# A change to a kernel

A Trainium2 kernel in raw Bass. Each change is traced through the code before it is run; then its result is given, and at the end why.

## The inputs

From the reference program:

~~~python
D_MODEL = 1024
BATCH = 1
SEQ = 2048
DEPTH = 1
GRID_W = 64
CTX_LEN = 256
N_BRANCH = 4
BR_W = D_MODEL // 4
HEAD_DIM = 64
N_HEADS = BR_W // HEAD_DIM
CHUNK = 128
NA_ROWS = 8
NA_COLS = 16
LORA_W = 64
LORA_A = 64
RW_IN = 3 * BR_W + LORA_W + LORA_A
POOL_WINDOWS = (2, 4, 8, 16)
EPS = 1e-6
GN_EPS = 64e-5
IN_COLS = 10 * BR_W + RW_IN + N_BRANCH * D_MODEL
SEGMENTS = (("gm_u", BR_W), ("gm_v", BR_W), ("gm_g", BR_W),
            ("na_q", BR_W), ("na_k", BR_W), ("na_v", BR_W), ("na_g", BR_W),
            ("rw_in", RW_IN), ("rw_g", BR_W),
            ("pl_p", BR_W), ("pl_g", BR_W),
            ("merge", N_BRANCH * D_MODEL))
kernel_name = "hybrid_gmlp_natten_rwkv7_pool_dit"
_drawn_inputs = setup_inputs
def setup_inputs(seed: int = 0) -> dict:
    key = jax.random.key(seed)
    ks = jax.random.split(key, 32)
    f32 = jnp.float32
    def nrm(k, shape, s):
        return jax.random.normal(k, shape, f32) * s
    L, D, H, N = DEPTH, D_MODEL, N_HEADS, HEAD_DIM
    return {
        "x": nrm(ks[0], (BATCH, SEQ, D), 1.0),
        "c": nrm(ks[1], (BATCH, D), 1.0),
        "ctx": nrm(ks[2], (BATCH, CTX_LEN, D), 1.0),
        "c_ctx": nrm(ks[3], (D,), 1.0),
        "ada_w": nrm(ks[4], (L, D, 3 * D), 0.5 * D ** -0.5),
        "ada_b": nrm(ks[5], (L, 3 * D), 0.02),
        "norm_g": 1.0 + nrm(ks[6], (L, D), 0.05),
        "w_in": nrm(ks[7], (L, D, IN_COLS), D ** -0.5),
        "gm_ln_g": 1.0 + nrm(ks[8], (L, H, N), 0.05),
        "gm_ln_b": nrm(ks[9], (L, H, N), 0.02),
        "gm_ws": nrm(ks[10], (L, H, CHUNK, CHUNK), CHUNK ** -0.5),
        "gm_bs": 1.0 + nrm(ks[11], (L, H, CHUNK), 0.05),
        "na_rpb": nrm(ks[12], (L, H, 2 * NA_ROWS - 1, 2 * NA_COLS - 1), 0.1),
        "rw_mu": jax.random.uniform(ks[13], (L, RW_IN), f32, 0.0, 1.0),
        "rw_w0": jax.random.uniform(ks[14], (L, 2, BR_W), f32, -6.0, -1.0),
        "rw_w2": nrm(ks[15], (L, 2, LORA_W, BR_W), 0.1),
        "rw_a0": nrm(ks[16], (L, 2, BR_W), 0.1),
        "rw_a2": nrm(ks[17], (L, 2, LORA_A, BR_W), 0.1),
        "rw_kk": 0.85 + nrm(ks[18], (L, BR_W), 0.05),
        "rw_ka": 1.0 + nrm(ks[19], (L, BR_W), 0.05),
        "rw_rk": nrm(ks[20], (L, H, N), 0.1),
        "rw_gn_g": 1.0 + nrm(ks[21], (L, BR_W), 0.05),
        "rw_gn_b": nrm(ks[22], (L, BR_W), 0.02),
        "pl_w": nrm(ks[23], (L, H, N, N), N ** -0.5),
        "pl_scale": 1.0 + nrm(ks[24], (L, BR_W), 0.1),
        "w_br": nrm(ks[25], (L, N_BRANCH, BR_W, D), BR_W ** -0.5),
        "w_out": nrm(ks[26], (L, D, D), D ** -0.5),
        "final_g": 1.0 + nrm(ks[27], (D,), 0.05),
    }
def setup_inputs(seed=0):
    import zlib
    import numpy as np
    out = dict(_drawn_inputs(seed))
    spreads = {}
    factors = {'ctx': 3.475,
     'c_ctx': 2.74,
     'ada_b': 3.502,
     'norm_g': 3.258,
     'gm_ln_g': 22.473,
     'gm_ln_b': 50.59,
     'gm_bs': 21.47,
     'na_rpb': 200.0,
     'rw_w2': 6.31,
     'rw_a0': 8.0,
     'rw_kk': 199.707,
     'rw_ka': 4.63,
     'rw_gn_g': 51.897,
     'rw_gn_b': 200.0,
     'pl_scale': 16.559}
    for name, (base, spread) in spreads.items():
        noise = np.random.default_rng([zlib.crc32(name.encode()), seed]).standard_normal(out[name].shape)
        drawn = base * np.exp(spread * noise) if base else spread * noise
        out[name] = __import__('jax').numpy.asarray(drawn.astype(out[name].dtype))
    for name, factor in factors.items():
        out[name] = (out[name] * factor).astype(out[name].dtype)
    return out
~~~

## The kernel

This version passes the check below. Parts that the changes do not touch are left out, as marked.

~~~python
import numpy as np
import concourse.bass as bass
from concourse import mybir
from contextlib import ExitStack
F32 = mybir.dt.float32
F32R = mybir.dt.float32r
ALU = mybir.AluOpType
ACT = mybir.ActivationFunctionType
AX = mybir.AxisListType
P = 128
D = 1024
KT = D // P
CTX = 256
SEQ = 2048
NT = CTX + SEQ
BLK = 512
NB = SEQ // BLK
BR = 256
CH = 64
# ... lines 20 to 29 left out
class Signal:
# ... lines 31 to 34 left out
    def mark(self, ins, inc=1):
        ins.then_inc(self.sem, inc)
# ... lines 37 to 41 left out
def front_stage(nc, t, s):
# ... lines 43 to 51 left out
    with ExitStack() as ctx:
# ... lines 53 to 64 left out
        ch, cl = sb("h_ctx_hi", [P, 3, 4, CTX], F32R), sb("h_ctx_lo", [P, 3, 4, CTX], F32R)
# ... lines 66 to 68 left out
        part = xr[:, 0:2, :].rearrange("p a (b t) -> p (a b) t", t=BLK)
        zc = part[:, 3, :].rearrange("p (c t) -> p c t", c=2)
        late, t2 = xr[:, 2, :], xr[:, 2:4, :].rearrange("p a (b t) -> p (a b) t", t=BLK)
        rows = zs[:, 1, :]
        ps = ctx.enter_context(nc.psum_tensor("proj_ps", [P, 8, BLK], F32))
# ... lines 74 to 92 left out
        V, A, T, G = nc.vector, nc.scalar, nc.tensor, nc.gpsimd
# ... lines 94 to 102 left out
        def _(sp):
            def load_raw(q, at):
                k = slice(0, 4) if q in (A11, A21) else slice(4, 8)
# ... lines 106 to 215 left out
        def _(pool):
            G.memset(s["ones"][:], 1.0).then_inc(ones_ready, 1)
            pool.wait_ge(ones_ready, 1)
            G.affine_select(out=s["ident"][:], in_=s["ones"][:], compare_op=ALU.is_equal, fill=0.0,
                            base=0, pattern=[[-1, P]], channel_multiplier=1).then_inc(ident_ready, 1)
        @block.scalar
        def _(act):
# ... lines 223 to 341 left out
            for i in range(2):
                A.copy(ch[:, i, :, :], craw[:, 4 * i:4 * i + 4, :]).then_inc(c_hi, 1)
# ... lines 344 to 346 left out
            A.copy(ch[:, 2, :, :], craw[:, 0:4, :]).then_inc(c_hi, 1)
# ... lines 348 to 370 left out
        def _(dve):
# ... lines 372 to 389 left out
            def sum_w(turn, n):
# ... lines 391 to 394 left out
                elif n == 1:
                    dve.wait_ge(w_sum, turn * 4 + 1)
                    V.tensor_tensor(raw[:, A11, :, :], raw[:, A21, :, :], raw[:, A11, :, :], ALU.subtract).then_inc(w_sum, 1)
                elif n == 2:
# ... lines 399 to 404 left out
            def evict(turn, n):
                q = {2: Z11, 4: Z22, 5: Z21, 6: Z12}.get(n)
                to = part[:, {0: 0, 1: 1, 3: 2}[n], :] if q is None else zs[:, q, :]
# ... lines 408 to 417 left out
                V.tensor_tensor(to, ps[:, BANK[n], :], part[:, {1: 0, 3: 0, 4: 2, 5: 0, 6: 1}[n], :], ALU.add).then_inc(ev, 1)
# ... lines 419 to 439 left out
            def single(half):
# ... lines 441 to 443 left out
                V.tensor_copy(part[:, 0, :], ps[:, 0, :]).then_inc(ev, 1)
# ... lines 445 to 453 left out
                V.tensor_tensor(zs[:, Z12, :], ps[:, 2, :], part[:, 0, :], ALU.add).then_inc(ev, 4)
# ... lines 455 to 600 left out
            def split_ctx(i):
                dve.wait_ge(c_hi, i + 1)
                V.tensor_tensor(cl[:, i, :, :], craw[:, 4 * (i % 2):4 * (i % 2) + 4, :], ch[:, i, :, :].bitcast(F32), ALU.subtract).then_inc(c_lo, 1)
# ... lines 604 to 616 left out
        def _(pe):
# ... lines 618 to 622 left out
            def mm(out, i, hi, lo, o, first):
                for k in range(4):
                    T.matmul(out, wh[:, i, k, :], hi[:, o, k, :], start=(first and k == 0), stop=False, skip_group_check=not first)
                    T.matmul(out, wh[:, i, k, :], lo[:, o, k, :], start=False, stop=False, skip_group_check=not first)
                    last = T.matmul(out, wl[:, i, k, :], hi[:, o, k, :], start=False, stop=(k == 3), skip_group_check=not first)
                return last
            def product(turn, i, fresh=None, c=None):
# ... lines 630 to 640 left out
                last = mm(ps[:, BANK[i], :], i, hh, hl, i, STARTS[i])
                if c is not None and i in (0, 2, 4, 5):
# ... lines 643 to 646 left out
                    last = mm(ps[:, 3 if i < 4 else 4, 0:CTX], i, ch, cl, {0: 0, 2: 1, 4: 0, 5: 2}[i], i in (0, 4))
# ... lines 648 to 656 left out
            def single(half):
# ... lines 658 to 660 left out
                mm(ps[:, 2, :], 0, hh, hl, T1, True)
                mm(ps[:, 0, :], 0, hh, hl, B11, True).then_inc(p_done, 2)
                mm(ps[:, 2, :], 2, hh, hl, B22, False)
                pe.wait_ge(ev, turn * 7 + 1)
                mm(ps[:, 0, :], 2, hh, hl, B21, False).then_inc(p_done, 5)
# ... lines 666 to 704 left out
class Results:
    def __init__(self, ctx, nc, name, results):
        self.sem = ctx.enter_context(nc.semaphore(name))
        self.at = {r: n + 1 for n, r in enumerate(results)}
# ... lines 709 to 711 left out
    def done(self, ins, result):
        assert self.names[self.n % self.each] == result, (self.names[self.n % self.each], result)
        self.n += 1
        ins.then_inc(self.sem, 1)
    def after(self, eng, turn, result):
        eng.wait_ge(self.sem, turn * self.each + self.at[result])
# ... lines 718 to 720 left out
    def own(self, eng, turn, ins, result):
        self.done(ins, result)
        self.after(eng, turn, result)
class Turns:
    def __init__(self, ctx, nc, name, results, each=None, first=0, leaves_out=((), ())):
        self.sem = ctx.enter_context(nc.semaphore(name))
        self.each, self.first = each or len(results), first
        self.at = {r: n + 1 for n, r in enumerate(results)}
        assert len(self.at) == len(results) <= self.each
        self.made = [[r for r in results if r not in leaves_out[d]] for d in range(2)]
        self.adds, self.n = [], [0, 0]
        for d in range(2):
            ends = [self.at[r] - 1 for r in self.made[d][1:]] + [self.each + self.at[self.made[1 - d][0]] - 1]
            self.adds.append({r: e - self.at[r] + 1 for r, e in zip(self.made[d], ends)})
    def done(self, ins, d, *results):
        for result in results:
            want = self.made[d][self.n[d] % len(self.made[d])]
            assert want == result, (want, result)
            self.n[d] += 1
        ins.then_inc(self.sem, sum(self.adds[d][result] for result in results))
    def after(self, eng, unit, result, back=0):
        k = (self.first - back) * self.each + self.at[result]
        if isinstance(unit, tuple):
            n, d = unit
            eng.wait_ge(self.sem, n * (2 * self.each) + (d * self.each + k))
        else:
            eng.wait_ge(self.sem, unit + (k - self.each))
    def own(self, eng, unit, ins, result):
        self.done(ins, unit[1], result)
        self.after(eng, unit, result)
NC_ALL = NT // CH
RB = 256
LEVELS = (1, 2, 4, 8, 16, 32)
DECAY = -float(np.exp(-0.5))
def recurrence_local_stage(nc, t, s, chain):
    with ExitStack() as ctx:
# ... lines 757 to 765 left out
        nx, ny, nt, rx = sb("kk_norm_sq", [P, 8]), sb("kk_norm_inv", [P, 8]), sb("kk_norm_step", [P, 8]), sb("kk_norm_rows", [P, 8, CH])
        AR, Rk = sb("a_r_hat", [P, 2, 2, RB]), sb("r_hat_kept", [P, 2, 2, RB])
        Bh, Kh = sb("b_hat", [P, 2, RB]), sb("k_hat", [P, 2, RB])
        Vt = sb("v_rows", [P, 2, 2 * P])
        Bt, Kt = sb("b_rows", [P, 2, 2 * P]), sb("k_rows", [P, 2, 2 * P])
        MB, MR, MK = sb("m_b", [P, 2, 2, 2, CH]), sb("m_r", [P, 2, 2, 2, CH]), sb("m_k", [P, 2, 2, 2, 2, CH])
        X0 = sb("inv_first", [P, 2, 2, 2, CH])
        X, Z, G = (sb(n, [P, 2, 2, 2, CH]) for n in ("inv", "inv_t", "inv_g"))
        WI, W = sb("w_in_rows", [P, 2, 2, 2, P]), sb("w_rows", [P, 2, 2, 2, P])
# ... lines 775 to 786 left out
        ps = ctx.enter_context(nc.psum_tensor("rw_ps", [P, 8, BLK], F32))
# ... lines 788 to 793 left out
        prep_v = Turns(ctx, nc, "prep_vector", [f"mix{j}" for j in mixes] + ["lw", "L", "Lx", "inc", "ksq"] + newton
                       + ["kd", "kds", "bt", "kk", "R", "kka", "A", "K", "B", "bonus"], U,
                       leaves_out=(("Lx", "inc", "kds", "bt", "bonus"), block_v))
        prep_a = Turns(ctx, nc, "prep_scalar", [f"scaled{j}" for j in mixes]
                       + ["th", "tw0", "tw1", "kkr0", "kkr1", "ta0", "ta1", "u0", "u1", "rrk0", "rrk1", "EI", "EN", "tot"], U,
                       leaves_out=((), block_a))
        main_v = Turns(ctx, nc, "main_vector", ["G1.", "P0.", "Q0.", "P1.", "Q1.", "MK.", "G2.", "G3.", "G4.", "G5.", "Ya0.", "Gs0.", "Ya1.", "Gs1."],
                       U, first=1, leaves_out=(("Ya0.", "Ya1."), ()))
        main_a = Turns(ctx, nc, "main_scalar", ["X1.", "Z1.", "X2.", "Z2.", "Bt.", "X3.", "Z3.", "Kt.", "V.", "X4.", "Z4.", "At.", "MV.", "Z5.",
                                                "W0.", "W1.", "Y0.", "Y1."], U, first=1, leaves_out=((), ("V.", "Y0.", "Y1.")))
# ... lines 804 to 811 stand in the diff
        Pst, Qst, tot = chain["P"], chain["Q"], chain["tot"]
        block = ctx.enter_context(nc.Block())
        row = lambda a: a.rearrange("l (m p) -> p (l m)", p=P)
        NBLK = NT // RB
        first_block = lambda n: isinstance(n, int) and n == 0
        def units(eng, prologue, unit):
# ... lines 818 to 820 left out
            with hinted_loop(nc, eng, 1, NBLK - 1) as n:
                unit(n, 0, (n, 1))
                unit(n, 1, (n + 1, 0))
            unit(NBLK - 1, 0, (NBLK - 1, 1))
            unit(NBLK - 1, 1, None)
        @block.sync
        def _(sp):
            def load(n):
                if not first_block(n):
                    sp.wait_ge(nbr_set, n)
                    prep_a.after(sp, (n - 1, 0), "scaled5")
                c0 = 0 if first_block(n) else n * RB + 1
# ... lines 833 to 858 left out
            with hinted_loop(nc, sp, 1, NBLK - 2) as n:
                turn(n, True)
            turn(NBLK - 2, False)
            turn(NBLK - 1, False)
            sp.wait_ge(g_stored, 16 * 2 * NBLK)
            sp.wait_ge(y_stored, 16 * NBLK)
            sp.wait_ge(b_stored, 16 * NBLK)
            sp.wait_ge(pad_out, 16)
        @block.gpsimd
        def _(pool):
            def neighbours(n):
                pool.wait_ge(z_in, n * 16 + 16)
                if not first_block(n):
                    prep_v.after(pool, (n - 1, 0), "mix5")
                nc.gpsimd.tensor_tensor(nbr[:], zin[:, :, 0:RB], zin[:, :, 2:RB + 2], ALU.add).then_inc(nbr_set, 1)
            def prologue():
                nc.gpsimd.memset(pad[:], 0.0).then_inc(pad_set, 1)
                one = s["ones"]
                for h in range(2):
                    rows = slice(h * CH, (h + 1) * CH)
                    masks.step(pool, nc.gpsimd.affine_select(out=i64[rows, :], in_=one[rows, 0:CH], compare_op=ALU.is_equal, fill=0.0, base=0,
                                                             pattern=[[-1, CH]], channel_multiplier=1))
                for h in range(2):
                    rows = slice(h * CH, (h + 1) * CH)
# ... lines 883 to 890 left out
                for v, b in enumerate(LEVELS):
                    n = CH // (2 * b)
                    view = lambda m: m.rearrange("p (n h b) -> p n h b", h=2, b=b)
                    for d in range(2):
                        for h in range(2):
                            rows = slice(h * CH, (h + 1) * CH)
# ... lines 897 to 908 left out
            def unit(n, d, nxt):
# ... lines 910 to 916 left out
                main_p.after(pool, (n, d), "G1.")
                pool.sem_inc(pool_go, 1)
                main_g.done(nc.gpsimd.tensor_copy(tiled(X0[:]), eight(i64[:, :])), d, "X0.")
                if d == 0 and not (isinstance(n, int) and n == NBLK - 1):
# ... lines 921 to 924 left out
                main_p.after(pool, (n, d), "G5.")
# ... lines 926 to 929 left out
        V, A, T = nc.vector, nc.scalar, nc.tensor
        flat = lambda a: a.rearrange("p a b -> p (a b)")
        eights = lambda a: a.rearrange("p q g m t -> p q (g m) t")
# ... lines 933 to 935 left out
        def _(dve):
# ... lines 937 to 940 left out
            consts_set.mark(V.memset(run1[:].rearrange("p a (c j) -> p a c j", j=CH)[:, :, :, 0:1], 0.0))
            dve.wait_ge(masks.sem, 2)
# ... lines 943 to 948 stand in the diff
            consts_set.mark(V.tensor_scalar(hpar[:], par[:, 3:7, :], 0.5, None, ALU.mult))
            consts_set.mark(V.tensor_scalar(hka[:], par[:, 1, :], 0.5, None, ALU.mult))
# ... lines 951 to 961 left out
            def decay(n, d):
                own = lambda ins, name: prep_v.own(dve, (n, d), ins, name)
# ... lines 964 to 970 left out
            def norms(n):
                own = lambda ins, name: prep_v.own(dve, (n, 0), ins, name)
# ... lines 973 to 976 left out
                for i in range(3):
                    own(V.tensor_tensor(nt[:], ny[:], nx[:], ALU.mult), f"n{i}a")
                    own(V.scalar_tensor_tensor(nt[:], nt[:], -0.5, ny[:], ALU.mult, ALU.mult), f"n{i}b")
                    own(V.scalar_tensor_tensor(ny[:], nt[:], 1.5, ny[:], ALU.add, ALU.mult), f"n{i}c")
# ... lines 981 to 988 left out
            def hats(n, d):
                done = lambda ins, name: prep_v.done(ins, d, name)
# ... lines 991 to 994 left out
                if not (first_block(n) and d == 0):
# ... lines 996 to 1000 left out
                done(V.scalar_tensor_tensor(chunks(AR[:, 0, :, :]), chunks(kk[:]), -1.0, padded(d, d), ALU.mult, ALU.mult), "A")
                prep_v.after(dve, (n, d), "kd")
                done(V.tensor_tensor(Kh[:], kd[:, d], EN[:], ALU.mult), "K")
                prep_v.after(dve, (n, d), "kka")
                done(V.scalar_tensor_tensor(Bh[:], kka[:], 0.5, EN[:], ALU.mult, ALU.mult), "B")
            bits = lambda a: a.bitcast(mybir.dt.int32)
            strict_of = lambda d: flat(tri[:, d, :, :]).rearrange("p (o k) -> p o k", o=1).to_broadcast([P, 8, 2 * CH])
            each_of = lambda mask: mask.rearrange("p (o k t) -> p o k t", o=1, k=1).to_broadcast([P, 2, 4, CH])
            pair_of = lambda bank, at: ps[:, bank:bank + 2, at:at + 256].rearrange("p q (k t) -> p q k t", t=CH)
            def first_scores(n, d):
                if not (first_block(n) and d == 0):
                    main_g.after(dve, (n, d), "MB.", back=1)
                head_p.after(dve, (n, d), "SB.")
                dve.sem_inc(dve_go, 1)
                head_v.done(V.copy_predicated(eights(MB[:]), bits(each_of(tri[:, d, 0, :])), pair_of(2, 0)), d, "MB.")
            def later_scores(n, d):
                head_v.done(V.tensor_tensor(eights(MR[:]), pair_of(2, 256), each_of(tri[:, d, 1, :]), ALU.mult), d, "MR.")
            def first_inverse(n, d):
                if not (first_block(n) and d == 0):
                    main_g.after(dve, (n, d), "X0.", back=1)
                head_p.after(dve, (n, d), "SM.")
                dve.sem_inc(dve_go, 1)
                head_v.done(V.copy_predicated(eights(X0[:]), bits(each_of(lev[:, d, 0, :])), pair_of(6, 0)), d, "X0.")
            def prologue():
# ... lines 1025 to 1028 left out
                rates(0, 0)
                hats(0, 0)
                dve.wait_ge(masks.sem, N_MASKS)
# ... lines 1032 to 1044 stand in the diff
                    to = lambda st: st[:, d, bass.ds(n * 4, 4), :, :].rearrange("p (g c) m j -> p g c m j", c=2)[:, :, c, :, :]
                    tt = tot[:, d, bass.ds(n * 4, 4), :].rearrange("p (g c) (m o) -> p g c m o", c=2, o=1)[:, :, c, :, :]
                    eye = i64[:, :].rearrange("p (a b j) -> p a b j", a=1, b=1).to_broadcast([P, 2, 2, CH])
                    done(V.tensor_tensor(to(Pst), pq[:, :, 0, :, :], eye, ALU.add), f"P{c}.")
                    done(V.tensor_tensor(to(Qst), pq[:, :, 1, :, :], tt.to_broadcast([P, 2, 2, CH]), ALU.mult), f"Q{c}.")
            def unit(n, d, nxt):
                done = lambda ins, *names: main_v.done(ins, d, *names)
# ... lines 1052 to 1063 stand in the diff
                        done(V.tensor_tensor(MK[:].rearrange("p q g m a t -> p (q g m) (a t)"),
                                             ps[:, 6:8, :].rearrange("p q (k t) -> p (q k) t", t=2 * CH), strict_of(d), ALU.mult), "MK.")
                    if v == 2 and nxt and d:
# ... lines 1067 to 1079 left out
                if d == 0:
                    prep_p.after(dve, (n, 1), "bonus")
                    if not first_block(n):
# ... lines 1083 to 1087 left out
                main_p.after(dve, (n, d), "GY.")
# ... lines 1089 to 1091 left out
                for c in range(2):
# ... lines 1093 to 1096 left out
                    if c == 0 and not (first_block(n) and d == 0):
                        dve.wait_ge(g_stored, (n * 2 + d) * 16)
                    of_chunk = lambda a: a.rearrange("p m (g c t) -> p c g m t", g=2, c=2)[:, c]
# ... lines 1100 to 1106 stand in the diff
            act.dma_start(par[:, 0, :], row(t["rw_kk"])).then_inc(consts_in, 16)
            act.dma_start(par[:, 1, :], row(t["rw_ka"])).then_inc(consts_in, 16)
# ... lines 1109 to 1112 left out
            def scaled(n):
                act.wait_ge(z_in, n * 16 + 16)
                if not first_block(n):
# ... lines 1116 to 1141 left out
            def exps(n, d):
                own = lambda ins, name: prep_a.done(ins, d, name)
# ... lines 1144 to 1159 left out
            def unit(n, d, nxt):
                own = lambda ins, name: main_a.done(ins, d, name)
                def factor(to, name, bank):
                    main_p.after(act, (n, d), name)
                    own(A.copy(to.rearrange("p q g m t -> p q (g m t)"), ps[:, bank:bank + 2, 0:256]), name)
                def rows(to, name, sent):
                    main_p.after(act, (n, d), sent)
# ... lines 1167 to 1169 left out
                factor(X[:], "X1.", 4)
                if nxt and d:
                    tanh_lo(nxt[0])
                factor(Z[:], "Z1.", 0)
                factor(X[:], "X2.", 4)
                if nxt:
                    rate(*nxt, "tw", lw, 0)
                factor(Z[:], "Z2.", 0)
                rows(Bt, "Bt.", "B.")
                if nxt and d:
                    raw_keys(nxt[0])
                factor(X[:], "X3.", 4)
                if nxt:
                    rate(*nxt, "ta", aa, 2)
                factor(Z[:], "Z3.", 0)
                rows(Kt, "Kt.", "K.")
# ... lines 1186 to 1191 left out
                if d == 0:
                    main_p.after(act, (n, d), "V.")
                    own(A.copy(flat(Vt[:]), ps[:, 6, :]), "V.")
                factor(X[:], "X4.", 4)
                factor(Z[:], "Z4.", 0)
                main_p.after(act, (n, d), "A.")
                own(A.copy(eights(WI[:, :, :, :, 0:CH]), ps[:, 6:8, 0:256].rearrange("p q (k t) -> p q k t", t=CH)), "At.")
# ... lines 1199 to 1202 left out
                main_p.after(act, (n, d), "MV.")
                own(A.copy(eights(WI[:, :, :, :, CH:P]), ps[:, 4:6, 0:256].rearrange("p q (k t) -> p q k t", t=CH)), "MV.")
                factor(Z[:], "Z5.", 0)
                for q in range(2):
                    main_p.after(act, (n, d), "W.")
                    own(A.copy(W[:, q].rearrange("p g m t -> p (g m t)"), ps[:, q, :]), f"W{q}.")
                if d == 0:
                    main_p.after(act, (n, 0), "GY.")
                    for c in range(2):
                        if c == 0 and not first_block(n):
# ... lines 1213 to 1217 left out
        def _(pe):
            mm = lambda o, l, r, start=True, stop=True: T.matmul(o, l, r, start=start, stop=stop)
            half = lambda h: slice(h * CH, (h + 1) * CH)
            tok = lambda g, c: slice(g * P + c * CH, g * P + (c + 1) * CH)
# ... lines 1222 to 1224 left out
            def go():
                pe.sem_inc(pe_go, 1)
            def w_lora(u, back):
                prep_a.after(pe, u, "th", back)
                go()
                for p in range(2):
                    last = mm(ps[:, 6, p * RB:(p + 1) * RB], lora[0:CH, p * P:(p + 1) * P], th[:])
                prep_p.done(last, 0, "tw")
            def a_lora(u, back):
                prep_a.after(pe, u, "tw1", back)
                go()
                for p in range(2):
                    last = mm(ps[:, 6, p * RB:(p + 1) * RB], lora[CH:P, p * P:(p + 1) * P], zf[CH:P, 6, :])
                prep_p.done(last, 0, "ta")
            def key_sums(u, back):
                prep_v.after(pe, u, "ksq", back)
                for g in range(2):
                    for p in range(2):
                        at = g * 4 + p * 2
                        last = mm(ps[:, 4, at:at + 2], ksq[:, p, g * P:(g + 1) * P], J[:, 0:P:CH])
                prep_p.done(last, 0, "ks")
            def norm_columns(u, back, *left_out):
                prep_v.after(pe, u, "rx", back)
                go()
# ... lines 1249 to 1253 left out
            def first_scores(u, back):
                prep_v.after(pe, u, "B", back)
                go()
                for g, m, q, c in tiles:
                    both = ps[half(c), 2 + q, :].rearrange("p (a k t) -> p a k t", a=2, t=CH)[:, :, g * 2 + m, :]
                    last = mm(both, Bh[half(q), m, tok(g, c)], AR[half(q), :, m, tok(g, c)])
                head_p.done(last, 0, "SB.")
            def first_inverse():
                go()
                for g, m, q, c in tiles:
                    at = (g * 2 + m) * CH
                    last = mm(ps[half(c), 6 + q, at:at + CH], AR[half(q), 0, m, tok(g, c)], Bh[half(q), m, tok(g, c)])
                head_p.done(last, 0, "SM.")
            def turned(src, name):
                for g in range(2):
                    for p in range(2):
# ... lines 1270 to 1279 stand in the diff
                            last = mm(ps[half(c), 6 + q, at:at + P], Kh[half(q), m, tok(g, c)], AR[half(q), :, m, tok(g, c)])
                        done(last, "SK.")
                    if v == 2:
                        main_v.after(pe, u, "MK.")
                        if more:
                            main_g.after(pe, u, "lora.", 1)
                            w_lora(u, -1)
                    if v == 3:
                        if more:
                            a_lora(u, -1)
                    if v == 4:
                        if more:
                            key_sums(u, -1)
                            prep_a.after(pe, u, "ta1", -1)
                            prep_v.after(pe, u, "mix5", -1)
                        go()
                        for g in range(2):
                            for p in range(2):
                                at = g * 256 + p * P
                                last = mm(ps[:, 6, at:at + P], zf[:, 4 + p, g * P:(g + 1) * P], chain["centre"][:])
                        done(last, "V.")
                    if v == 5:
                        go()
                        for g, m, q, c in tiles:
                            at, vt = (g * 2 + m) * CH, m * P + q * CH
                            last = mm(ps[half(q ^ c), 4 + q, at:at + CH], MK[half(c), q, g, m, 0, :], Vt[half(c), g, vt:vt + CH])
                        done(last, "MV.")
                        main_a.after(pe, u, "At.")
                        if more:
                            norm_columns(u, -1)
                def between(v):
                    if v == 2:
                        go()
                        turned(Bh, "B.")
                    if v == 3:
                        main_a.after(pe, u, "Bt.")
                        go()
                        turned(Kh, "K.")
                    if v == 4:
                        main_a.after(pe, u, "V.")
                        go()
                        for g in range(2):
                            for m in range(2):
                                at = (g * 2 + m) * CH
                                for q in range(2):
                                    for c in range(2):
                                        last = mm(ps[half(q ^ c), 6 + q, at:at + CH], AR[half(q), 0, m, tok(g, c)], i64[half(q), :])
                        done(last, "A.")
                for v in range(1, 6):
# ... lines 1329 to 1332 left out
                    go()
                    for g, m, q, c in tiles:
                        at = (g * 2 + m) * CH
# ... lines 1336 to 1342 stand in the diff
                    else:
                        main_a.after(pe, u, f"Z{v - 1}.")
                    if v == 4 and more:
                        prep_v.after(pe, u, "nx", -1)
                    main_v.after(pe, u, f"G{v}.")
                    go()
                    if v < 5:
                        for g, m, q, c in tiles:
                            at, j = (g * 2 + m) * CH, at_z(v, q, c)
# ... lines 1352 to 1357 stand in the diff
                        at, j = (g * 2 + m) * CH, at_z(v, q, c)
                        last = mm(ps[z(v + 1, q, c), at_z(v + 1, q, c), at:at + CH], G[z(v, q, c), j, g, m, :], Z[z(v, q, c), j, g, m, :])
                    done(last, f"Z{v}.")
                    between(v)
                if more:
                    prep_v.after(pe, u, "bt", -1)
                    go()
                    prep_p.done(mm(ps[:, 6, :], J[:], flat(kds[:])), 0, "bonus")
                main_a.after(pe, u, "Z5.")
                go()
                for g, m, q, c in tiles:
                    at = (g * 2 + m) * P
                    last = mm(ps[half(c), q, at:at + P], Z[z(6, q, c), q, g, m, :], WI[z(6, q, c), q, g, m, :])
                done(last, "W.")
# ... lines 1372 to 1376 left out
                go()
                for g in range(2):
                    for m in range(2):
                        for part in range(3):
                            for q in range(2):
                                for c in range(2):
                                    at = g * P + m * CH
                                    o_g, o_y = (ps[half(q), 4 + c, i * 256 + at:i * 256 + at + CH] for i in range(2))
                                    if part == 0:
                                        mm(o_g, W[half(c), q, g, m, 0:CH], MR[half(c), q, g, m, :])
                                    elif part == 1:
                                        mm(o_y, W[half(c), q, g, m, CH:P], MR[half(c), q, g, m, :], stop=False)
# ... lines 1389 to 1411 stand in the diff
            w_lora(E, 0)
            a_lora(E, 0)
            key_sums(E, 0)
            norm_columns(E, 0, "bonus")
            first_scores(E, 0)
            first_inverse()
# ... lines 1418 to 1423 stand in the diff
L_BONUS, L_RG, L_BIAS, L_PROBS = L_OUT + BLK, L_OUT + 2 * BLK, L_OUT + 3 * BLK, L_OUT
L_W, L_ROWS = ((0, 2 * D), (0, 4 * D), (0, 6 * D), (1, 4 * D)), 2 * D
# ... lines 1426 to 1432 left out
        chain = {"P": ctx.enter_context(nc.sbuf_tensor("chunk_p", [P, 2, NC_ALL, 2, CH], F32)),
                 "Q": ctx.enter_context(nc.sbuf_tensor("chunk_q", [P, 2, NC_ALL, 2, CH], F32)),
                 "tot": ctx.enter_context(nc.sbuf_tensor("chunk_decay", [P, 2, NC_ALL, 2], F32)),
                 "centre": ctx.enter_context(nc.sbuf_tensor("head_centre", [P, P], F32))}
        recurrence_local_stage(nc, t, s, chain)
        recurrence_chain_stage(nc, t, s, chain)
def recurrence_chain_stage(nc, t, s, chain):
    with ExitStack() as ctx:
        sb = lambda name, shape, dt=F32: ctx.enter_context(nc.sbuf_tensor(name, shape, dt))
        sem = lambda name: ctx.enter_context(nc.semaphore(name))
        CL, CC, NCK = SEQ // CH, CTX // CH, BLK // P
        AHEAD, EACH, STEPS, NK = 2, 8, NC_ALL - 2, 2 * NCK * 2
# ... lines 1445 to 1449 left out
        sq, rows, dev, gout = sb("norm_sq", [P, 2, BLK]), sb("norm_rows", [P, NCK, BR]), sb("norm_dev", [P, 3, 2, BLK]), sb("gm_out", [P, 2, 2, BLK])
        sums, nx, ny, nt = sb("norm_sums", [P, NK]), sb("norm_var", [P, 2, NK]), sb("norm_root", [P, 2, NK]), sb("norm_step", [P, 2, NK])
# ... lines 1452 to 1456 left out
        ps = ctx.enter_context(nc.psum_tensor("chain_ps", [P, 8, BLK], F32))
# ... lines 1458 to 1481 left out
        o_p = Results(ctx, nc, "rw_products", ["o0", "o1"])
# ... lines 1483 to 1485 left out
        V, A, T, G = nc.vector, nc.scalar, nc.tensor, nc.gpsimd
        half = lambda h: slice(h * CH, (h + 1) * CH)
# ... lines 1488 to 1505 left out
        def _(sp):
            cols = lambda b: slice(Z_LAT + b * BLK, Z_LAT + (b + 1) * BLK)
# ... lines 1508 to 1516 left out
            def load_g(b):
                lat = slice(CTX + b * BLK, CTX + (b + 1) * BLK)
                for d in range(2):
                    sp.dma_start(g_of(b)[:, d], t["gT"][d, :, :, lat].rearrange("m p t -> p m t")).then_inc(g_in[b % 2], 16)
            def load_y(b):
                lat = slice(CTX + b * BLK, CTX + (b + 1) * BLK)
# ... lines 1523 to 1528 left out
            def load_gates(b):
                lat = slice(CTX + b * BLK, CTX + (b + 1) * BLK)
# ... lines 1531 to 1537 left out
            def load_na(m, first, name):
                rows = late_part(s["late"], first, NT)
                sp.dma_start(rows[:, :, 0:CTX], z(m, slice(Z_CTX, Z_CTX + CTX))).then_inc(s["na_in"][name], 16)
                sp.dma_start(rows[:, :, CTX:NT], z(m, slice(Z_LAT, Z_LAT + SEQ))).then_inc(s["na_in"][name], 16)
# ... lines 1542 to 1581 left out
            o_p.after(sp, 0, "o1")
            load_gates(2)
            load_y(2)
            sp.dma_start(late_part(s["late"], L_Q, SEQ), z(T_Q, slice(Z_LAT, Z_LAT + SEQ))).then_inc(s["na_in"]["q"], 16)
# ... lines 1586 to 1591 left out
            o_p.after(sp, 3, "o1")
# ... lines 1593 to 1601 left out
        def _(pool):
            def roots(results, b, after, vectors):
                x, y = vectors
                own = lambda ins, name: results.own(pool, b, ins, name)
                after()
                for i in range(3):
                    own(G.tensor_tensor(nt[:, 0], y, x, ALU.mult), f"n{i}a")
                    own(G.tensor_tensor(nt[:, 0], nt[:, 0], y, ALU.mult), f"n{i}b")
                    own(G.tensor_scalar(nt[:, 0], nt[:, 0], -0.5, 1.5, ALU.mult, ALU.add), f"n{i}c")
                    own(G.tensor_tensor(y, y, nt[:, 0], ALU.mult), f"n{i}d")
# ... lines 1612 to 1619 left out
            def mask_bias():
                masks, bias = s["na_masks"], late_part(s["late"], L_BIAS, NDR * GRID)
                pool.wait_ge(s["na_bias_in"], 16 * 4)
                for h in range(2):
                    w = bias[half(h), :, :].rearrange("p m (r c) -> p m r c", c=GRID)
                    for m in range(2):
                        masks.step(pool, G.affine_select(out=w[:, m, :, 0:GRID - 16], in_=w[:, m, :, 0:GRID - 16], compare_op=ALU.is_ge,
                                                         fill=-1e30, base=8, pattern=[[0, NDR], [1, GRID - 16]], channel_multiplier=-1))
                        masks.step(pool, G.affine_select(out=w[:, m, :, 16:GRID], in_=w[:, m, :, 16:GRID], compare_op=ALU.is_gt,
                                                         fill=-1e30, base=8 - 16, pattern=[[0, NDR], [-1, GRID - 16]], channel_multiplier=1))
            for b in range(NB):
# ... lines 1631 to 1637 left out
                gm_g.done(G.tensor_tensor(dev[:, 1], gin[:, b % 2, 0:2, :], gin[:, b % 2, 4:6, :], ALU.mult), "ug")
# ... lines 1639 to 1642 left out
        def _(pe):
# ... lines 1644 to 1661 left out
            def mixed(b, p, part):
                if part == 0:
                    gm_n.after(pe, b, "rows1")
                    gm_v.earlier(pe, b, f"s{p}")
                for c in range(2 * part, 2 * part + 2):
                    for g in (2 * p, 2 * p + 1):
                        last = T.matmul(ps[half(g % 2), 2 + p, c * P:(c + 1) * P], rows[:, c, g * CH:(g + 1) * CH], wt[:, g, :], start=True, stop=True)
                if part:
# ... lines 1670 to 1693 left out
            for b in range(NB):
                for j in range(2 * EACH):
# ... lines 1696 to 1698 left out
                    elif 4 <= j < 8:
# ... lines 1700 to 1703 left out
                    elif j >= 8:
# ... lines 1705 to 1711 left out
            def outputs(b, p):
# ... lines 1713 to 1715 left out
                elif b == 0:
                    gm_n.after(pe, NB - 1, f"rows{p}")
                for c in range(8):
                    for d in range(2):
                        for h in range(2):
                            ch = CC + b * 8 + c
                            i = ch if d == 0 else NC_ALL - 1 - ch + CC
                            last = T.matmul(ps[half(h), 6 * (b % 2) + p, c * CH:(c + 1) * CH], state(d, p, i)[half(h), :],
                                            g_of(b)[half(h), d, p, c * CH:(c + 1) * CH], start=(d == 0), stop=(d == 1))
                o_p.done(last, f"o{p}")
# ... lines 1726 to 1773 left out
        def _(act):
# ... lines 1775 to 1832 left out
            for cols in (slice(0, BLK), slice(BLK, SEQ)):
                A.activation(q[:, :, cols], q[:, :, cols], ACT.Copy, scale=CH ** -0.5).then_inc(s["na_q_scaled"], 1)
        @block.vector
        def _(dve):
# ... lines 1837 to 1886 left out
            for b in range(NB):
                for j in range(2 * EACH):
# ... lines 1889 to 1894 left out
                    if j == 7 + late:
                        if b:
                            gm_n.after(dve, b - 1, "rows1")
                        seed(lambda ins, name: gm_n.own(dve, b, ins, name), sums[:], EPS, b)
# ... lines 1899 to 1904 left out
            def summed(b, p):
                if p == 0:
                    if b == 3:
                        rw_v.after(dve, 0, "out")
                    elif b:
                        gm_v.after(dve, NB - 1, "m1")
                    dve.wait_ge(y_in[b % 2], 16 * (b // 2 + 1))
                o_p.after(dve, b, f"o{p}")
                rw_o.done(V.tensor_tensor(of_block(b)[:, p, :], ps[:, 6 * (b % 2) + p, :], gin[:, b % 2, p, :], ALU.add), f"o{p}")
            def statistics(b):
# ... lines 1915 to 1917 left out
                seed(lambda ins, name: rw_x.own(dve, b, ins, name), ps[:, 5, b * NK:(b + 1) * NK], GN_EPS, b)
            def last_roots():
                x, y, n = nx[:, (NB - 1) % 2], ny[:, (NB - 1) % 2], nt[:, 1]
# ... lines 1921 to 1993 left out
def attention_stage(nc, t, s):
# ... lines 1995 to 1997 left out
    with ExitStack() as ctx:
# ... lines 1999 to 2007 left out
        on = s["heads"]
        st = sb("softmax_stats", [P, 4, 2, 3])
        rsum = sb("softmax_rsum", [P, 2])
        EDGE = 8
# ... lines 2012 to 2015 left out
        ps = ctx.enter_context(nc.psum_tensor("na_ps", [P, 8, BLK], F32))
# ... lines 2017 to 2022 left out
        row = lambda name, r: Results(ctx, nc, name, r)
# ... lines 2024 to 2026 left out
        bs = row("back_scalar", ["P0", "P1"])
# ... lines 2028 to 2030 left out
        V, A, T = nc.vector, nc.scalar, nc.tensor
        half = lambda h: slice(h * CH, (h + 1) * CH)
# ... lines 2033 to 2050 left out
        def _(sp):
            lat = slice(Z_LAT, Z_LAT + SEQ)
# ... lines 2053 to 2066 left out
            for first, end in PARTS:
# ... lines 2068 to 2085 left out
                c = slice(first * GRID, end * GRID)
# ... lines 2087 to 2089 left out
            for b in range(NB):
                sp.wait_ge(pl_out, b + 1)
                c = slice(b * BLK, (b + 1) * BLK)
                sp.dma_start(t["branchT"][6:8, :, c].rearrange("m p t -> p m t"), pg[:, :, c]).then_inc(pl_stored, 16)
        @block.gpsimd
        def _(pool):
# ... lines 2096 to 2116 left out
            step = lambda ins: pstep.step(pool, ins)
            G = nc.gpsimd
            W = SEQ + 2 * EDGE
            mid = slice(EDGE, EDGE + SEQ)
            for p in range(2):
                pool.wait_ge(pool_in, 16 * (p + 1))
                step(G.tensor_tensor(s2[:, 1:W], pp[:, 0:W - 1], pp[:, 1:W], ALU.add))
                step(G.tensor_tensor(s4[:, 2:W - 1], s2[:, 1:W - 2], s2[:, 3:W], ALU.add))
                if p:
                    step(G.tensor_tensor(s8[:, 4:W - 3], s4[:, 2:W - 5], s4[:, 6:W - 1], ALU.add))
                    step(G.tensor_tensor(s2[half(1), 8:W - 7], s8[half(1), 4:W - 11], s8[half(1), 12:W - 3], ALU.add))
                for h, src in enumerate((s8, s2) if p else (s2, s4)):
                    c, w = half(h), 2 << (2 * p + h)
                    for sd, cols in ((0, slice(EDGE, 2 * EDGE)), (1, slice(SEQ, SEQ + EDGE))):
# ... lines 2131 to 2140 left out
            for k in range(KT):
                rows = s["wo_rows"][:, k * D:(k + 1) * D]
                G.tensor_tensor(rows, rows, q[:, 0, 0:D], ALU.mult).then_inc(scaled, 1)
# ... lines 2144 to 2319 left out
def merge_and_output_stage(nc, t, s):
    NP, NTT = 4, SEQ // P
    with ExitStack() as ctx:
# ... lines 2323 to 2337 left out
        ps = ctx.enter_context(nc.psum_tensor("late_ps", [P, 4, 2, BLK], F32))
# ... lines 2339 to 2344 left out
        tiles, first_bank = sem("out_products"), sem("first_bank_products")
# ... lines 2346 to 2351 left out
        V, A, T = nc.vector, nc.scalar, nc.tensor
# ... lines 2353 to 2611 left out
def late_stages(nc, t, s):
    EDGE = 8
# ... lines 2614 to 2632 left out
    half, first = L_W[i]
# ... lines 2634 to 2649 left out
        ctx.enter_context(nc.allow_non_contiguous_dma(reason="parameters as columns"))
# ... lines 2651 to 2678 left out
~~~

## The check

Each version is built for the chip and then run in the instruction-level simulator with its race detector on. The run must end, and the outputs must be finite and agree with the reference within bounds. A version can fail by a data race, a semaphore race, a deadlock, NaN or inf, wrong values, a read of memory that it has not written, or a refusal by the build. The simulator fills memory that was never written with NaN and refuses most reads of bytes that still belong to an earlier tile.

## Change 1, to the kernel above

~~~diff
--- before.py
+++ after.py
@@ -804,8 +804,8 @@
         main_g = Turns(ctx, nc, "main_pool", ["Z.", "R.", "X0.", "lora.", "MB."], U, first=1)
         head_v = Turns(ctx, nc, "head_vector", ["MB.", "X0.", "MR."], U)
         prep_p = Turns(ctx, nc, "prep_products", ["tw", "ta", "ks", "rnT", "bonus"])
-        main_p = Turns(ctx, nc, "main_products", ["G1.", "SK.", "X1.", "Z1.", "G2.", "X2.", "Z2.", "B.", "G3.", "X3.", "Z3.", "K.",
-                                                  "G4.", "V.", "X4.", "Z4.", "A.", "G5.", "MV.", "Z5.", "W.", "GY.", "PQ."])
+        main_p = Turns(ctx, nc, "main_products", ["G1.", "PQ.", "X1.", "SK.", "Z1.", "G2.", "X2.", "Z2.", "B.", "G3.", "X3.", "Z3.", "K.",
+                                                  "G4.", "V.", "X4.", "Z4.", "A.", "G5.", "MV.", "Z5.", "W.", "GY."])
         head_p = Turns(ctx, nc, "head_products", ["SB.", "SM."])
         nbr_set, pe_go, dve_go, kept_set, centre_set = (sem(n) for n in ("neighbours_set", "pe_go", "dve_go", "kept_identities_set", "centre_set"))
         pool_go, lora_set = sem("pool_go"), sem("first_lora_set")
@@ -943,6 +943,8 @@
             eye = i64[:, :].rearrange("p (o t) -> p o t", o=1).to_broadcast([P, 8, CH])
             for kept in (MB, X0):
                 V.tensor_copy(kept[:].rearrange("p q g m t -> p (q g m) t"), eye).then_inc(kept_set, 1)
+            for rows in (W, Bt, Kt, Vt):
+                V.memset(rows[:], 0.0).then_inc(kept_set, 1)
             dve.wait_ge(consts_in, 16 * 12)
             consts_set.mark(V.tensor_scalar(omu[:], mu[:], -1.0, 1.0, ALU.mult, ALU.add))
             consts_set.mark(V.tensor_scalar(hmu[:], mu[:], 0.5, None, ALU.mult))
@@ -1032,13 +1034,14 @@
                 for d in range(2):
                     ident = i64[:, :].rearrange("p (o t) -> p o t", o=1).to_broadcast([P, len(LEVELS) - 1, CH])
                     consts_set.step(dve, V.tensor_tensor(lev[:, d, 1:, :], lev[:, d, 1:, :], ident, ALU.add))
-                dve.wait_ge(kept_set, 2)
+                dve.wait_ge(kept_set, 6)
                 first_scores(0, 0)
                 first_inverse(0, 0)
                 later_scores(0, 0)
                 dve.sem_inc(main_v.sem, main_v.each)
-            def last_products(n, d, done):
-                main_p.after(dve, (n, d), "PQ.")
+            def last_products(n, d, done, after=None):
+                if after:
+                    main_p.after(dve, after, "PQ.")
                 prep_a.after(dve, (n, d), "tot")
                 for c in range(2):
                     pq = ps[:, c, :].rearrange("p (g q m j) -> p g q m j", g=2, q=2, m=2)
@@ -1052,12 +1055,15 @@
                 for v in range(1, 6):
                     main_p.after(dve, (n, d), f"G{v}.")
                     mask = lev[:, d, v, :].rearrange("p (a b t) -> p a b t", a=1, b=1).to_broadcast([P, 2, 4, CH])
-                    done(V.tensor_tensor(eights(G[:]), ps[:, 2:4, 0:256].rearrange("p q (k t) -> p q k t", t=CH), mask, ALU.mult), f"G{v}.", *(("P0.", "Q0.", "P1.", "Q1.") if v == 1 and d == 0 and first_block(n) else ()))
+                    done(V.tensor_tensor(eights(G[:]), ps[:, 2:4, 0:256].rearrange("p q (k t) -> p q k t", t=CH), mask, ALU.mult), f"G{v}.")
                     if v == 1:
                         if d:
-                            last_products(n, 0, done)
-                        elif not first_block(n):
-                            last_products(n - 1, 1, done)
+                            last_products(n, 0, done, (n, 1))
+                        elif first_block(n):
+                            main_p.after(dve, (n, d), "PQ.")
+                            done(V.memset(nt[:], 0.0), "P0.", "Q0.", "P1.", "Q1.")
+                        else:
+                            last_products(n - 1, 1, done, (n, 0))
                         if nxt and d:
                             mix(nxt[0], (6,))
                         main_p.after(dve, (n, d), "SK.")
@@ -1100,7 +1106,7 @@
                     done(V.tensor_tensor(of_chunk(gst[:]), ps[:, 4 + c, 0:256].rearrange("p (g m t) -> p g m t", g=2, m=2),
                                          of_chunk(Rk[:, d]), ALU.add), f"Gs{c}.")
             units(dve, prologue, unit)
-            last_products(NBLK - 1, 1, lambda ins, name: ins.then_inc(dve_go, 1))
+            last_products(NBLK - 1, 1, lambda ins, name: ins.then_inc(dve_go, 1), (NBLK, 0))
         @block.scalar
         def _(act):
             act.dma_start(mu[:], row(t["rw_mu"])).then_inc(consts_in, 16)
@@ -1270,10 +1276,28 @@
                         at = g * 256 + p * P
                         last = T.transpose(ps[:, 7, at:at + P], src[:, p, g * P:(g + 1) * P], s["ident"][:])
                 main_p.done(last, 0, name)
+            def chunk_products():
+                go()
+                for g in range(2):
+                    for m in range(2):
+                        at = g * 256 + m * CH
+                        for part in range(3):
+                            for q in range(2):
+                                for c in range(2):
+                                    ch = slice(m * P + q * CH, m * P + (q + 1) * CH)
+                                    bh = Bt[half(c), g, ch]
+                                    o_p, o_q = (ps[half(q), c, at + i * P:at + i * P + CH] for i in range(2))
+                                    if part == 0:
+                                        mm(o_p, W[half(c), q, g, m, 0:CH], bh)
+                                    elif part == 1:
+                                        mm(o_q, bh, W[half(c), q, g, m, CH:P], stop=False)
+                                    else:
+                                        last = mm(o_q, Kt[half(c), g, ch], Vt[half(c), g, ch], start=False)
+                return last
             def unit(u, more):
                 done = lambda ins, name: main_p.done(ins, 0, name)
                 def beside(v):
-                    if v == 1:
+                    if v == 0:
                         go()
                         for g, m, q, c in tiles:
                             at = (g * 2 + m) * P
@@ -1336,7 +1360,10 @@
                         x = X0[half(c), q, g, m, :] if v == 1 else X[half(c), q, g, m, :]
                         last = mm(ps[z(v, q, c), 2 + at_z(v, q, c), at:at + CH], MB[half(c), q, g, m, :], x)
                     done(last, f"G{v}.")
-                    beside(v)
+                    if v == 1:
+                        done(chunk_products(), "PQ.")
+                    else:
+                        beside(v)
                     if v == 1:
                         main_g.after(pe, u, "Z.")
                         main_a.after(pe, u, "Y1.", 1)
@@ -1352,6 +1379,7 @@
                             last = mm(ps[half(c), 4 + q, at:at + CH], Z[z(v, q, c), j, g, m, :], G[z(v, q, c), j, g, m, :])
                         done(last, f"X{v}.")
                         if v == 1:
+                            beside(0)
                             main_v.after(pe, u, "Q1.")
                             go()
                     for g, m, q, c in tiles:
@@ -1389,23 +1417,6 @@
                                     else:
                                         last = mm(o_y, Vt[half(c), g, m * P + q * CH:m * P + (q + 1) * CH], MK[half(c), q, g, m, 1, :], start=False)
                 done(last, "GY.")
-                go()
-                for g in range(2):
-                    for m in range(2):
-                        at = g * 256 + m * CH
-                        for part in range(3):
-                            for q in range(2):
-                                for c in range(2):
-                                    ch = slice(m * P + q * CH, m * P + (q + 1) * CH)
-                                    bh = Bt[half(c), g, ch]
-                                    o_p, o_q = (ps[half(q), c, at + i * P:at + i * P + CH] for i in range(2))
-                                    if part == 0:
-                                        mm(o_p, W[half(c), q, g, m, 0:CH], bh)
-                                    elif part == 1:
-                                        mm(o_q, bh, W[half(c), q, g, m, CH:P], stop=False)
-                                    else:
-                                        last = mm(o_q, Kt[half(c), g, ch], Vt[half(c), g, ch], start=False)
-                done(last, "PQ.")
             E = U
             pe.wait_ge(centre_set, 1)
             pe.wait_ge(lora_set, 1)
@@ -1418,6 +1429,7 @@
             with nc.Fori(E, 2 * NBLK * E, E, engines=bass.OrderedEngineSet([pe.engine]), hint_back_edge=True, head_slot={pe.engine: 0}) as u:
                 unit(u, True)
             unit(2 * NBLK * E, False)
+            main_p.done(chunk_products(), 0, "G1.", "PQ.")
 LATE = 4 * NC_ALL * CH
 L_G, L_K, L_Q, L_V = 0, 0, NT, NT + SEQ
 L_OUT = L_V + NT
~~~

### Trace

1. The diff, in order.
   - `main_p` order: "PQ." goes from 23rd to 2nd, and "SK." from 2nd to 4th.
   - DVE setup: memsets of `W`, `Bt`, `Kt`, `Vt`, each adding 1 to `kept_set`.
   - DVE prologue: the `kept_set` wait goes from 2 to 6. `last_products` takes the unit whose "PQ." it awaits.
   - DVE `unit`: G1 no longer carries P0..Q1. The first block gets a "PQ." wait and a memset of `nt`; the other calls name the following unit.
   - DVE tail: waits for `(NBLK, 0)`.
   - PE: `chunk_products` (banks 0 and 1) is now a function called after G1. The SK products become `beside(0)`, called after X1. The block after GY is removed, and one final call adds "G1.","PQ.".

2. Counts of `main_p`. Both lists have 23 names, so `each` stays 23. Nothing is left out, so every result adds 1; for the last, "GY.", the end is 23+1-1 = 23 and the add is 1. A unit's PE order is G1 done, `done(chunk_products(), "PQ.")`, X1, `beside(0)` with SK, Z1, `beside`/`between` and so on to GY. This equals the new list, so the assertion in `done` holds. The traced body makes 23 results, so every unit starts again at "G1.".

3. Which wait means which products? PQ in unit k+1 belongs to unit k.
   - First unit: the wait for `(0,0)` "PQ." is 2, and the products are of the zeroed buffers.
   - Unit (0,1): `last_products(0, 0, done, (0,1))` waits for 23+2 = 25, the second unit's PQ, which holds (0,0).
   - Middle, unit (4,0): `last_products(3, 1, done, (4,0))` waits for 4*46+2 = 186, with PQ of (3,1).
   - Tail: NBLK = 2304/256 = 9, so the wait is 414+2 = 416. PE makes 18*23 = 414, and the final call adds 2 on one instruction.
   The counts meet exactly.

4. Are the operands of the delayed products still those of the old unit? They read `W`, `Bt`, `Kt`, `Vt`. ScalarE rewrites `Bt` in `rows(Bt, "Bt.", "B.")`, `Kt` after "K.", `Vt` after "V.", and `W` after "W.". All four `main_p` results come later than "PQ." in the same unit. The Trainium skill states that matmuls start and complete in program order, so each rewrite waits until the old reads are over. For unit (n,0), `Vt` still holds block n-1, which is right for (n-1,1); for (n,1) it holds block n, right for (n,0). `MK`, `MR`, `AR` and `Bh` are not read by the moved products.

5. Does PE know the old values have been written? The previous unit's GY already reads `W` and `Vt`, and its waits precede it. The lines between W and GY are left out; the old PQ directly after the printed GY had no wait of its own, and the moved call stands later on the same queue. "Bt." and "Kt." come before "W1." in the order of `main_a`.

6. The first unit: who writes the operands? `V.memset(rows[:], 0.0).then_inc(kept_set, 1)` runs four times, with two copies before it, which gives 6. DVE waits for 6 before `first_scores(0, 0)` and `first_inverse(0, 0)`, whose `head_v` increments publish MB and X0. G1 multiplies `MB` by `X0`; its waiting lines 1329-1332 are left out, but the operands come from those increments. PQ follows G1, so the memsets are complete. All four tiles are fully covered, so no NaN enters. Later ScalarE writes are ordered behind them through PE.

7. Banks 0 and 1. Could the moved PQ overwrite something unread? Their earlier content is W's product, which ScalarE copies as W0 and W1, and GY needs those copies. After PQ, Z1 writes banks 0 and 1 only after `main_v.after(pe, u, "Q1.")`. In a normal unit DVE reads P0, Q0, P1, Q1 after "PQ." and then raises Q1. So PE neither overwrites these banks nor touches them during the reads. Meanwhile DVE reads G1 from banks 2 and 3, X1 writes 4 and 5, and SK writes 6 and 7.

8. Accumulation within PQ: parts 0, 1 and 2 keep their order. Both values of q write different halves, and both values of c different banks. The start of `o_q` comes before its own accumulating matmul with no other start in that bank and half between. X1, SK or Z1 do not interleave.

9. SK after X1: does any reader or writer of banks 6 and 7, `Kh` or `AR` suffer? DVE awaits "SK." by name (4), then makes MK, and PE awaits "MK." only at v = 2. The first `w_lora` into bank 6 follows that wait. The earlier content of 6 and 7 was read for X0, which G1 used. The rewriting waits of `hats` are partly left out; nothing printed puts the next hats before the A and K products, which follow SK.

10. Could the new order form a cycle? DVE: G1, wait PQ, P/Q, wait SK. PE: G1, PQ, wait G1, X1, SK, wait Q1, Z1. PQ needs nothing from this unit's DVE, and SK needs no Q1. `prep_a` "tot" belongs to an earlier unit. In the first trip the memset raises P0 to Q1 together, sum 4, and PE passes Q1. No cycle.

11. Is `nt` free for its memset? `norms` waits through `own` after each step, so the prologue's uses are complete. The next `norms` needs key sums made at PE's v = 4, long after PE has passed Q1, so its completion reaches DVE through Z1 and G2. Its bytes carry no value anyone needs before they are rewritten.

12. `main_v` bookkeeping: for d = 0, G1 adds 1, the memset adds 4 and MK follows; the former single increment was 5. The totals agree. The extra `pe_go` increment at the end meets no printed wait.

13. Operands: the memsets are fp32 in SBUF on VectorE. `W[:]` has four free dims but is contiguous, and the ISA's tensor layout is 4-D per the Trainium skill, so nothing printed refuses it. `chunk_products` uses only `half`, `mm`, `go` and buffers in scope.

14. Weighing: the riskiest new access is the late read of `Bt`, `Kt`, `Vt` and `W` one unit on. It is closed by ScalarE's waits on "B.", "K.", "V." and "W.", all behind "PQ.". The first-trip read is closed by `dve.wait_ge(kept_set, 6)`. What remains is unseen lines that might name "PQ." and the rank of the `W` memset. The forecast is that the version passes.

Verdict before the run: it passes the check (chance of passing: 86 in 100).

### Result

The version passed the check. It also gave the right result on a Trainium2 chip.

## Why change 1 passed

A near version failed with a data race:

~~~text
PsumBankConflict: PSUM bank conflict (core 0): PE WRITE(rw_ps) and the earlier PE WRITE(rw_ps) both use PSUM bank 0, partitions 64-95, and nothing orders them: the earlier instruction is PE instruction #5543 and engine PE is only synchronized with PE instructions through #5496. PSUM collision: two Tensor Engine matmuls from different row tiles (stationary operands at SBUF partitions 0 and 64, tiling mode 64x64) write the same PSUM bank quadrant (partitions 64-127 and 64-127) without ordering. The PE array runs different row tiles of one tiling mode concurrently; on trn2 this is NRT error 1004 (PSUM_COLLISION) at 4 or more fp32 columns per matmul and silently wrong sums at 1-2 columns.
[cut]
~~~

From that version to this one:

~~~diff
--- before.py
+++ after.py
@@ -1056,9 +1056,12 @@
                     main_p.after(dve, (n, d), f"G{v}.")
                     mask = lev[:, d, v, :].rearrange("p (a b t) -> p a b t", a=1, b=1).to_broadcast([P, 2, 4, CH])
-                    done(V.tensor_tensor(eights(G[:]), ps[:, 2:4, 0:256].rearrange("p q (k t) -> p q k t", t=CH), mask, ALU.mult), f"G{v}.", *(("P0.", "Q0.", "P1.", "Q1.") if v == 1 and d == 0 and first_block(n) else ()))
+                    done(V.tensor_tensor(eights(G[:]), ps[:, 2:4, 0:256].rearrange("p q (k t) -> p q k t", t=CH), mask, ALU.mult), f"G{v}.")
                     if v == 1:
                         if d:
                             last_products(n, 0, done, (n, 1))
-                        elif not first_block(n):
+                        elif first_block(n):
+                            main_p.after(dve, (n, d), "PQ.")
+                            done(V.memset(nt[:], 0.0), "P0.", "Q0.", "P1.", "Q1.")
+                        else:
                             last_products(n - 1, 1, done, (n, 0))
                         if nxt and d:
~~~

The easiest place to break was PE overwriting its own banks in the first unit. `chunk_products` now writes banks 0 and 1 after G1, and Z1 writes them again. Z1's guard is `main_v.after(pe, u, "Q1.")`, so it is safe only if Q1 implies that PQ is finished. In later units `last_products` waits for "PQ." before it raises Q1. In the first unit there is nothing to save, so `main_p.after(dve, (n, d), "PQ.")` followed by the memset that raises "P0." to "Q1." does this instead.

The near version raised those four results with G1's own product, so Q1 could be met while PQ was in flight. The message reports two PE writes in bank 0 of `rw_ps`, from stationary operands at partitions 0 and 64 in mode 64x64. The pair is likely a PQ product and a Z1 product of the first unit; the message does not name them. PQ is 48 matmuls, which fits #5543 lying past a synchronization through #5496.

The rule comes from the message and the PSUM page: different row tiles of one tiling mode may not write one bank and quadrant at once. Program order on PE does not replace that wait. Before the change no PQ preceded the first Z1, so raising Q1 with G1 was harmless.

The trace in hindsight. The forecast was right, but the trace reached the deciding wait only in passing. Step 7 shows Q1 guarding Z1 "in a normal unit", as protection of the DVE reads. Step 10 lists "wait PQ" and the first-trip memset, but only to exclude a cycle. No step asks whether PQ and Z1 products from different row tiles could overlap, and step 14 ranks the late operand reads as riskiest.

Step 12 is false in "for d = 0, G1 adds 1, the memset adds 4": this holds only in the first block; later d = 0 units raise those four by `last_products`.

Steps 5, 6, 9 and 11 rested partly on left-out lines. The pass settles those doubts for this check, and the build settles the `W` memset of step 13. The right result on the chip is from its own run.

To carry over. When products move ahead of others that write the same PSUM bank and quadrant from different row tiles of one tiling mode, check in the first trip too that the semaphore between them is raised only after the earlier products finish, even if nobody reads them.
